# Top-expert selection: semaphores between the Vector engine, ScalarE and TensorE merged into the step counter, with a small Vector write after each step's wait

A Trainium2 kernel in raw Bass, reviewed for correctness before it was run.

## The reference

~~~python
import jax, jax.numpy as jnp
from jax import lax
import numpy as np
D_MODEL = 1024
BATCH = 1
SEQ = 1024
DEPTH = 1
D_MIX = D_MODEL
D_CONV = D_MIX // 2
CONV_GROUPS = 8
CONV_WIDTH = 31
D_HGRN = D_MIX - D_CONV
HGRN_HEADS = 4
HGRN_HEAD_DIM = D_HGRN // HGRN_HEADS
HGRN_CHUNK = 64
D_IN = 2 * D_CONV + 4 * D_HGRN
PEER_HEADS = 8
PEER_KEY_DIM = 256
PEER_N_KEYS = 128
PEER_N_EXPERTS = PEER_N_KEYS * PEER_N_KEYS
PEER_TOPK = 16
PEER_BLOCK = 128
EPS = 1e-6
kernel_name = "hybrid_conv_hgrn2_peer_block"
def rmsnorm(x, g):
    xf = x.astype(jnp.float32)
    xf = xf * lax.rsqrt(jnp.mean(xf * xf, axis=-1, keepdims=True) + EPS)
    return (xf * g.astype(jnp.float32)).astype(x.dtype)
def conformer_conv(a, gate, conv_w, conv_b, norm_g, norm_b):
    bsz, s, _ = a.shape
    h = a * jax.nn.sigmoid(gate)
    h = lax.conv_general_dilated(
        h, conv_w[:, None, :].astype(h.dtype), window_strides=(1,),
        padding=[(CONV_WIDTH - 1, 0)],
        dimension_numbers=('NWC', 'WIO', 'NWC'),
        feature_group_count=D_CONV) + conv_b.astype(h.dtype)
    hf = h.astype(jnp.float32).reshape(bsz, s, CONV_GROUPS, D_CONV // CONV_GROUPS)
    mu = jnp.mean(hf, axis=-1, keepdims=True)
    var = jnp.mean(jnp.square(hf - mu), axis=-1, keepdims=True)
    hf = ((hf - mu) * lax.rsqrt(var + EPS)).reshape(bsz, s, D_CONV)
    hf = hf * norm_g.astype(jnp.float32) + norm_b.astype(jnp.float32)
    return jax.nn.silu(hf).astype(a.dtype)
def _hgrn2_chunk(state, inp):
    q, k, v, log_f = inp
    b = jnp.cumsum(log_f, axis=2)
    inter = jnp.einsum('bhtk,bhkv->bhtv', q * jnp.exp(b), state)
    tri = jnp.tril(jnp.ones((HGRN_CHUNK, HGRN_CHUNK), dtype=bool))
    diff = b[:, :, :, None, :] - b[:, :, None, :, :]
    decay = jnp.exp(jnp.where(tri[:, :, None], diff, -jnp.inf))
    scores = jnp.einsum('bhtk,bhsk,bhtsk->bhts', q, k, decay)
    intra = jnp.einsum('bhts,bhsv->bhtv', scores, v)
    b_last = b[:, :, -1, :]
    state = (jnp.exp(b_last)[..., None] * state
             + jnp.einsum('bhsk,bhsv->bhkv', k * jnp.exp(b_last[:, :, None, :] - b), v))
    return state, inter + intra
def hgrn2(q_in, f_in, i_in, g_in, lb, norm_g):
    bsz, s, _ = q_in.shape
    shp = (bsz, s, HGRN_HEADS, HGRN_HEAD_DIM)
    lbh = lb.reshape(HGRN_HEADS, HGRN_HEAD_DIM)
    z = f_in.astype(jnp.float32).reshape(shp)
    f = lbh + (1.0 - lbh) * jax.nn.sigmoid(z)
    log_f = jnp.log(f)
    k = (1.0 - lbh) * jax.nn.sigmoid(-z)
    q = jax.nn.silu(q_in.astype(jnp.float32)).reshape(shp)
    v = i_in.astype(jnp.float32).reshape(shp)
    nc = s // HGRN_CHUNK
    def to_chunks(t):
        return t.reshape(bsz, nc, HGRN_CHUNK, HGRN_HEADS, HGRN_HEAD_DIM).transpose(1, 0, 3, 2, 4)
    state0 = jnp.zeros((bsz, HGRN_HEADS, HGRN_HEAD_DIM, HGRN_HEAD_DIM), jnp.float32)
    _, o = lax.scan(_hgrn2_chunk, state0,
                    (to_chunks(q), to_chunks(k), to_chunks(v), to_chunks(log_f)))
    o = o.transpose(1, 0, 3, 2, 4).reshape(shp)
    o = o * lax.rsqrt(jnp.mean(o * o, axis=-1, keepdims=True) + EPS)
    o = o.reshape(bsz, s, D_HGRN) * norm_g.astype(jnp.float32)
    o = o * jax.nn.silu(g_in.astype(jnp.float32))
    return o.astype(q_in.dtype)
def peer(xn, w_query, sub_keys, u_tab, v_tab):
    bsz, s, d = xn.shape
    xt = xn.reshape(-1, d)
    t = xt.shape[0]
    q = (xt @ w_query).reshape(t, PEER_HEADS, 2, PEER_KEY_DIM // 2)
    sc = jnp.einsum('thpd,hpnd->thpn', q, sub_keys).astype(jnp.float32)
    s1, i1 = lax.top_k(sc[:, :, 0], PEER_TOPK)
    s2, i2 = lax.top_k(sc[:, :, 1], PEER_TOPK)
    cand = (s1[..., :, None] + s2[..., None, :]).reshape(t, PEER_HEADS, PEER_TOPK * PEER_TOPK)
    top_s, ci = lax.top_k(cand, PEER_TOPK)
    experts = (jnp.take_along_axis(i1, ci // PEER_TOPK, axis=-1) * PEER_N_KEYS
               + jnp.take_along_axis(i2, ci % PEER_TOPK, axis=-1))
    gate = jax.nn.softmax(top_s, axis=-1).astype(xn.dtype)
    nb = t // PEER_BLOCK
    def block(args):
        xb, eb, gb = args
        u = u_tab[eb]
        act = jax.nn.gelu(jnp.einsum('thkd,td->thk', u, xb), approximate=False)
        return jnp.einsum('thk,thkd->td', gb * act, v_tab[eb])
    y = lax.map(block, (xt.reshape(nb, PEER_BLOCK, d),
                        experts.reshape(nb, PEER_BLOCK, PEER_HEADS, PEER_TOPK),
                        gate.reshape(nb, PEER_BLOCK, PEER_HEADS, PEER_TOPK)))
    return y.reshape(bsz, s, d)
def setup_inputs(seed: int = 0) -> dict:
    key = jax.random.key(seed)
    ks = jax.random.split(key, 16)
    f32 = jnp.float32
    nrm = lambda k, shp, sc: jax.random.normal(k, shp, f32) * sc
    return {
        "x": jax.random.normal(ks[0], (BATCH, SEQ, D_MODEL), f32),
        "norm_mix_g": 1.0 + nrm(ks[1], (DEPTH, D_MODEL), 0.02),
        "w_in": nrm(ks[2], (DEPTH, D_MODEL, D_IN), D_MODEL ** -0.5),
        "conv_w": nrm(ks[3], (DEPTH, CONV_WIDTH, D_CONV), CONV_WIDTH ** -0.5),
        "conv_b": nrm(ks[4], (DEPTH, D_CONV), 0.02),
        "conv_norm_g": 1.0 + nrm(ks[5], (DEPTH, D_CONV), 0.02),
        "conv_norm_b": nrm(ks[6], (DEPTH, D_CONV), 0.02),
        "hgrn_lb_logits": nrm(ks[7], (DEPTH + 1, D_HGRN), 0.1),
        "hgrn_norm_g": 1.0 + nrm(ks[8], (DEPTH, D_HGRN), 0.02),
        "w_out": nrm(ks[9], (DEPTH, D_MIX, D_MODEL), D_MIX ** -0.5),
        "norm_ffn_g": 1.0 + nrm(ks[10], (DEPTH, D_MODEL), 0.02),
        "peer_w_query": nrm(ks[11], (DEPTH, D_MODEL, PEER_HEADS * PEER_KEY_DIM), D_MODEL ** -0.5),
        "peer_sub_keys": nrm(ks[12], (DEPTH, PEER_HEADS, 2, PEER_N_KEYS, PEER_KEY_DIM // 2),
                             (PEER_KEY_DIM // 2) ** -0.5),
        "peer_u": nrm(ks[13], (DEPTH, PEER_N_EXPERTS, D_MODEL), D_MODEL ** -0.5),
        "peer_v": nrm(ks[14], (DEPTH, PEER_N_EXPERTS, D_MODEL), 0.5),
        "final_norm_g": 1.0 + nrm(ks[15], (D_MODEL,), 0.02),
    }
def reference(x, norm_mix_g, w_in, conv_w, conv_b, conv_norm_g, conv_norm_b, hgrn_lb_logits,
              hgrn_norm_g, w_out, norm_ffn_g, peer_w_query, peer_sub_keys, peer_u, peer_v,
              final_norm_g):
    lb_all = jnp.cumsum(jax.nn.softmax(hgrn_lb_logits.astype(jnp.float32), axis=0), axis=0)
    splits = [D_CONV, 2 * D_CONV, 2 * D_CONV + D_HGRN, 2 * D_CONV + 2 * D_HGRN,
              2 * D_CONV + 3 * D_HGRN]
    h = x
    for l in range(DEPTH):
        xn = rmsnorm(h, norm_mix_g[l])
        proj = xn @ w_in[l]
        a, a_gate, qh, fh, ih, gh = jnp.split(proj, splits, axis=-1)
        y_conv = conformer_conv(a, a_gate, conv_w[l], conv_b[l], conv_norm_g[l], conv_norm_b[l])
        y_hgrn = hgrn2(qh, fh, ih, gh, lb_all[l], hgrn_norm_g[l])
        h = h + jnp.concatenate([y_conv, y_hgrn], axis=-1) @ w_out[l]
        h = h + peer(rmsnorm(h, norm_ffn_g[l]), peer_w_query[l], peer_sub_keys[l],
                     peer_u[l], peer_v[l])
    return rmsnorm(h, final_norm_g)
_drawn_inputs = setup_inputs
def setup_inputs(seed=0):
    import zlib
    import numpy as np
    out = dict(_drawn_inputs(seed))
    spreads = {}
    factors = {}
    for name, (base, spread) in spreads.items():
        noise = np.random.default_rng([zlib.crc32(name.encode()), seed]).standard_normal(out[name].shape)
        drawn = base * np.exp(spread * noise) if base else spread * noise
        out[name] = __import__('jax').numpy.asarray(drawn.astype(out[name].dtype))
    for name, factor in factors.items():
        out[name] = (out[name] * factor).astype(out[name].dtype)
    return out
~~~

## The kernel before

This version passed the check below.

Parts that the change does not touch are left out, as marked.

~~~python
from contextlib import ExitStack
import concourse.bass as bass
from concourse import mybir
from concourse.bass import ds
P = 128
T = 1024
D = 1024
TB = T // P
KC = D // P
HALF = 512
NH = T // HALF
CG = 4
TAPS = 31
PAD = TAPS - 1
GROUP = 64
CHUNK = 64
LEVELS = 6
HEADS = 8
HP = 2 * HEADS
NK = 128
TOPK = 16
SEL = HEADS * TOPK
GT = 32
CPG = 4
GROUPS = NK // CPG
EPS = 1e-6
NEG = -3.0e38
ALU = mybir.AluOpType
ACT = mybir.ActivationFunctionType
# ... lines 30 to 33 left out
AX = mybir.AxisListType
PAR = {}
# ... lines 36 to 40 left out
NPAR = _at
# ... lines 42 to 99 left out
def hybrid_block(nc, x, const_f, const_b, const_m, params, w_stream, w_v, w_out, w_q, keys, u_t, v_t,
                 final_g, out, gates):
    top = ExitStack()
    with top:
        def sb(ctx, name, shape, dt):
            return ctx.enter_context(nc.sbuf_tensor(name, shape, dt))
        def sems(name):
            return top.enter_context(nc.semaphore(name))
        psum = top.enter_context(nc.psum_tensor("psum", [P, 8, HALF], F32))
# ... lines 109 to 162 left out
def mixer(nc, ctx, sb, sems, psum, xn, y, ident, group_mean, head_mean, restart, cm, param, lbs,
          w_stream, w_v):
    W_SLOTS = 2
# ... lines 166 to 188 left out
    F_PAIRS, GATE_PAIRS, A_PAIRS, Q_PAIRS, G_PAIRS = (0, 2), (2, 4), (4, 6), (6, 8), (8, 10)
# ... lines 190 to 316 left out
    LV = LEVELS
# ... lines 318 to 430 left out
                pe.wait_ge(kt_ok, n)
                for hh in range(CG):
                    last = pe.transpose(bank(2)[:, hh, :], k_end[:, hh, :], ident)
                last.then_inc(kt_mm, 1)
                pe.wait_ge(kt_ok, n + 1)
                pe.wait_ge(s_ok, 2 * n)
                for c in range(2):
                    r = slice(c * CHUNK, (c + 1) * CHUNK)
                    for hh in range(CG):
                        last = pe.matmul(bank(3 + c)[:, hh, :], k_end_t[r, hh, :], v_blk[r, hh, :],
                                         start=True, stop=True)
                    last.then_inc(u_mm, 1)
                pe.wait_ge(sc_ok, n * (LV + 1) + (LV + 1))
                pe.wait_ge(o_ok, n)
                for hh in range(CG):
                    pe.matmul(bank(5)[:, hh, :], v_blk[:, hh, :], att[:, hh, :], start=(hh == 0), stop=False,
                              skip_group_check=True)
                pe.wait_ge(q_mul, n * (LV + 1) + (LV + 1))
                for c in range(2):
                    pe.wait_ge(s_ok, 2 * n + c)
                    for hh in range(CG):
                        last = pe.matmul(bank(5)[:, hh, c * CHUNK:(c + 1) * CHUNK], state[c][:, hh, :],
                                         q_beg[:, hh, c * CHUNK:(c + 1) * CHUNK], start=False,
                                         stop=(c == 1), skip_group_check=True)
                    last.then_inc(o_mm, 1)
    rt = xn[:, :, :].rearrange("p a (b n) -> p (a b) n", b=2)
    yt = y[:, :, :].rearrange("p a (b n) -> p (a b) n", b=2)
    N = 2 * 2 * CG
    CV = 2 * CG
    mean_mm, mean_ok, sq_ok, ms_mm = sems("cn_mean_mm"), sems("cn_mean_ok"), sems("cn_sq"), sems("cn_ms_mm")
    ms_ok, rt_ok, rc_ok, ya_ok = sems("cn_ms_ok"), sems("cn_rt"), sems("cn_rc"), sems("cn_ya")
    mix_done = sems("mix_done")
    with nc.Block() as blk:
        @blk.tensor
        def _(pe):
            with pe.Fori(0, CV // 4) as i:
                for j in range(4):
                    pe.wait_ge(mean_ok, 4 * i)
                    pe.matmul(psum[:, j, :], group_mean, yt[:, ds(4 * i + j, 1), :].rearrange("p a n -> p (a n)"),
                              start=True, stop=True).then_inc(mean_mm, 1)
            with pe.Fori(0, N // 4) as i:
                for j in range(4):
                    pe.wait_ge(sq_ok, 4 * i + j + 1)
                    pe.wait_ge(ms_ok, 4 * i)
                    sq = rt[:, ds(4 * i + j, 1), :].rearrange("p a n -> p (a n)")
                    pe.matmul(psum[:, j, :], group_mean, sq, start=True, stop=True)
                    pe.matmul(psum[:, 4 + j, :], head_mean, sq, start=True, stop=True).then_inc(ms_mm, 1)
        @blk.scalar
        def _(act):
            with act.Fori(0, N) as i:
                act.wait_ge(mean_ok, CV)
                act.activation(rt[:, ds(i, 1), :], yt[:, ds(i, 1), :], ACT.Square).then_inc(sq_ok, 1)
            with act.Fori(0, N) as i:
                act.wait_ge(ms_ok, i + 1)
                act.activation(rt[:, ds(i, 1), :], rt[:, ds(i, 1), :], ACT.Sqrt).then_inc(rt_ok, 1)
            g, b = param("conv_g"), param("conv_nb")
            for c in range(CG):
                act.wait_ge(ya_ok, 2 * c + 2)
                act.activation(y[:, c, :], y[:, c, :], ACT.Silu, scale=g[:, c:c + 1],
                               bias=b[:, c:c + 1]).then_inc(mix_done, 1)
        @blk.vector
        def _(dve):
            with dve.Fori(0, CV // 4) as i:
                for j in range(4):
                    dve.wait_ge(mean_mm, 4 * i + j + 1)
                    a = yt[:, ds(4 * i + j, 1), :].rearrange("p a n -> p (a n)")
                    dve.tensor_tensor(a, a, psum[:, j, :], ALU.subtract).then_inc(mean_ok, 1)
            for first, base in ((0, 0), (CV // 4, 4)):
                with dve.Fori(first, first + CV // 4) as i:
                    for j in range(4):
                        dve.wait_ge(ms_mm, 4 * i + j + 1)
                        dve.tensor_scalar(rt[:, ds(4 * i + j, 1), :].rearrange("p a n -> p (a n)"),
                                          psum[:, base + j, :], EPS, None, ALU.add).then_inc(ms_ok, 1)
            with dve.Fori(0, N) as i:
                dve.wait_ge(rt_ok, i + 1)
                a = rt[:, ds(i, 1), :]
                dve.reciprocal(a, a).then_inc(rc_ok, 1)
            with dve.Fori(0, N) as i:
                dve.wait_ge(rc_ok, i + 1)
                a = yt[:, ds(i, 1), :]
                dve.tensor_tensor(a, a, rt[:, ds(i, 1), :], ALU.mult).then_inc(ya_ok, 1)
            g = param("hgrn_g")
            for c in range(CG):
                dve.wait_ge(ya_ok, CV + 2 * c + 2)
                dve.scalar_tensor_tensor(out=y[:, CG + c, :], in0=y[:, CG + c, :], scalar=g[:, c:c + 1],
                                         in1=gte[:, c, :], op0=ALU.mult, op1=ALU.mult)
def project_out(nc, ctx, sb, sems, psum, y, h_acc, x, w_out):
    wo = sb(ctx, "wo", [P, KC, D], F32)
    wo_in, x_in, o_mm, h_ok = sems("wo_in"), sems("x_in"), sems("wo_mm"), sems("h_ok")
    with nc.Block() as blk:
        @blk.sync
        def _(sp):
            sp.dma_start(wo[:, :, :], w_out.rearrange("(k p) n -> p k n", p=P)).then_inc(wo_in, 16)
            sp.dma_start(h_acc[:, :, :], x.rearrange("(t p) n -> p t n", p=P)).then_inc(x_in, 16)
        @blk.tensor
        def _(pe):
            pe.wait_ge(wo_in, 16)
            for i in range(2 * TB):
                t, h = i // 2, i % 2
                if i >= 8:
                    pe.wait_ge(h_ok, i - 7)
                for k in range(KC):
                    last = pe.matmul(psum[:, i % 8, :], y[:, k, t * P:(t + 1) * P],
                                     wo[:, k, h * HALF:(h + 1) * HALF], start=(k == 0), stop=(k == KC - 1))
                last.then_inc(o_mm, 1)
        @blk.vector
        def _(dve):
            dve.wait_ge(x_in, 16)
            for i in range(2 * TB):
                t, h = i // 2, i % 2
                dve.wait_ge(o_mm, i + 1)
                a = h_acc[:, t, h * HALF:(h + 1) * HALF]
                dve.tensor_tensor(a, a, psum[:, i % 8, :], ALU.add).then_inc(h_ok, 1)
def queries(nc, ctx, sb, sems, psum, xn2, xh, xl, w_q, keys, scores):
    wr = sb(ctx, "wq_ring", [P, 2, D], F32)
    qt = sb(ctx, "qt", [P, 2, T], F32)
    kt = sb(ctx, "kt", [P, HP, NK], F32)
    k_in = sems("keys_in")
    w_in = [sems(f"wq_in{s}") for s in range(2)]
    q_mm = [sems(f"q_mm{b}") for b in range(4)]
    q_ok = [sems(f"q_ok{b}") for b in range(4)]
    s_mm = [sems(f"s_mm{b}") for b in range(4)]
    s_ok = [sems(f"s_ok{b}") for b in range(4)]
    hi_ok = sems("xh_ok")
    lo_ok = sems("xl_ok")
    with nc.Block() as blk:
        @blk.sync
        def _(sp):
            sp.dma_start(kt[:, :, :], keys).then_inc(k_in, 16)
            with sp.Fori(0, HP // 2) as pair:
                for s in range(2):
                    sp.wait_ge(q_mm[2 * s + 1], pair)
                    sp.dma_start(wr[:, s, :], w_q[ds(pair * 2 + s, 1), :, :].rearrange(
                        "a p n -> (a p) n")).then_inc(w_in[s], 16)
        @blk.tensor
        def _(pe):
            pe.wait_ge(k_in, 16)
            with pe.Fori(0, HP // 2) as pair:
                for s in range(2):
                    pe.wait_ge(w_in[s], 16 * pair + 16)
                    for h in range(NH):
                        b = 2 * s + h
                        pe.wait_ge(q_ok[b], pair)
                        for k in range(KC):
                            last = pe.matmul(psum[:, b, :], wr[:, s, k * P:(k + 1) * P],
                                             xn2[:, k, h * HALF:(h + 1) * HALF],
                                             start=(k == 0), stop=(k == KC - 1))
                        last.then_inc(q_mm[b], 1)
                for s in range(2):
                    for h in range(NH):
                        b = 2 * s + h
                        pe.wait_ge(q_ok[b], pair + 1)
                        pe.wait_ge(s_ok[b], pair)
                        for j in range(4):
                            last = pe.matmul(psum[:, 4 + b, j * P:(j + 1) * P],
                                             qt[:, s, h * HALF + j * P:h * HALF + (j + 1) * P],
                                             kt[:, ds(2 * pair + s, 1), :].rearrange("p a n -> p (a n)"),
                                             start=True, stop=True)
                        last.then_inc(s_mm[b], 1)
        @blk.scalar
        def _(act):
            with act.Fori(0, HP // 2) as pair:
                for b in range(4):
                    act.wait_ge(q_mm[b], pair + 1)
                    act.wait_ge(s_mm[b], pair)
                    act.activation(qt[:, b // 2, (b % 2) * HALF:(b % 2 + 1) * HALF], psum[:, b, :],
                                   ACT.Copy).then_inc(q_ok[b], 1)
            for k in range(KC):
                act.activation(xh[:, k, :], xn2[:, k, :], ACT.Copy).then_inc(hi_ok, 1)
        @blk.gpsimd
        def _(pool):
            for k in range(KC):
                pool.wait_ge(hi_ok, k + 1)
                pool.tensor_tensor(xl[:, k, :], xn2[:, k, :], xh[:, k, :], ALU.subtract).then_inc(lo_ok, 1)
        @blk.vector
        def _(dve):
            with dve.Fori(0, HP // 2) as pair:
                for s in range(2):
                    for h in range(NH):
                        b = 2 * s + h
                        dve.wait_ge(s_mm[b], pair + 1)
                        dve.tensor_copy(scores[:, 4 * h:4 * h + 4, ds(2 * pair + s, 1), :].rearrange(
                            "p t a n -> p t (a n)"),
                            psum[:, 4 + b, :].rearrange("p (t n) -> p t n", t=4)).then_inc(s_ok[b], 1)
def top_experts(nc, ctx, sb, sems, psum, scores, ident, iota16, sel_t):
    sc = sb(ctx, "tk_sc", [P, HP, NK], F32)
    rest = sb(ctx, "tk_rest", [P, HP, NK], F32)
    best = sb(ctx, "tk_best", [P, HP, TOPK], F32)
    bidx = sb(ctx, "tk_bidx", [P, HP, TOPK], U32)
    bidf = sb(ctx, "tk_bidf", [P, HP, TOPK], F32)
    cand = sb(ctx, "tk_cand", [P, HEADS, TOPK * TOPK], F32)
    crest = sb(ctx, "tk_crest", [P, HEADS, TOPK * TOPK], F32)
    tops = sb(ctx, "tk_tops", [P, HEADS, TOPK], F32)
    ci = sb(ctx, "tk_ci", [P, HEADS, TOPK], U32)
    cab = sb(ctx, "tk_cab", [P, 2, SEL], U32)
    cabf = sb(ctx, "tk_cabf", [P, 2, SEL], F32)
    hit = sb(ctx, "tk_hit", [P, 2, SEL, TOPK], F32)
    sel = sb(ctx, "tk_sel", [P, 3, SEL], F32)
    ex = sb(ctx, "tk_ex", [P, HEADS, TOPK], F32)
    es = sb(ctx, "tk_es", [P, 2, HEADS], F32)
    sc_in, step, e_in, e_ok = sems("tk_in"), sems("tk_step"), sems("tk_e_in"), sems("tk_e_ok")
    picked, found = sems("tk_picked"), sems("tk_found")
    sel_ok, tp, tp_ok = sems("tk_sel_ok"), sems("tk_tp"), sems("tk_tp_ok")
    STEPS = 16
    with nc.Block() as blk:
        @blk.scalar
        def _(act):
            with act.Fori(0, TB) as n:
                act.wait_ge(step, STEPS * n + 0)
                act.activation(sc[:, :, :], scores[:, ds(n, 1), :, :].rearrange("p a h n -> p (a h) n"),
                               ACT.Copy).then_inc(sc_in, 1)
                act.wait_ge(e_in, n + 1)
                act.activation(ex[:, :, :], ex[:, :, :], ACT.Exp).then_inc(e_ok, 1)
                act.wait_ge(tp, n + 1)
                act.activation(sel_t[:, :, ds(n * P, P)], psum[:, 0, 0:3 * P].rearrange("p (a t) -> p a t", a=3),
                               ACT.Copy).then_inc(tp_ok, 1)
        @blk.vector
        def _(dve):
            with dve.Fori(0, TB) as n:
                done = [0]
                def then(ins):
                    done[0] += 1
                    ins.then_inc(step, 1)
                    dve.wait_ge(step, STEPS * n + done[0])
                dve.wait_ge(sc_in, n + 1)
                for h in range(HP):
                    last = dve.max(best[:, h, 0:8], sc[:, h, :])
                then(last)
                for h in range(HP):
                    dve.match_replace(rest[:, h, :], best[:, h, 0:8], sc[:, h, :], NEG)
                    last = dve.max_index(bidx[:, h, 0:8], best[:, h, 0:8], sc[:, h, :])
                then(last)
                for h in range(HP):
                    last = dve.max(best[:, h, 8:16], rest[:, h, :])
                then(last)
                for h in range(HP):
                    last = dve.max_index(bidx[:, h, 8:16], best[:, h, 8:16], rest[:, h, :])
                then(last)
                two = best[:, :, :].rearrange("p (h a) k -> p h a k", a=2)
                a = two[:, :, 0:1, :].rearrange("p h a k -> p h k a").to_broadcast([P, HEADS, TOPK, TOPK])
                b = two[:, :, 1:2, :].to_broadcast([P, HEADS, TOPK, TOPK])
                dve.tensor_copy(bidf[:, :, :], bidx[:, :, :])
                then(dve.tensor_tensor(cand[:, :, :].rearrange("p h (a b) -> p h a b", a=TOPK), a, b, ALU.add))
                for h in range(HEADS):
                    last = dve.max(tops[:, h, 0:8], cand[:, h, :])
                then(last)
                for h in range(HEADS):
                    dve.match_replace(crest[:, h, :], tops[:, h, 0:8], cand[:, h, :], NEG)
                    last = dve.max_index(ci[:, h, 0:8], tops[:, h, 0:8], cand[:, h, :])
                then(last)
                for h in range(HEADS):
                    last = dve.max(tops[:, h, 8:16], crest[:, h, :])
                then(last)
                for h in range(HEADS):
                    last = dve.max_index(ci[:, h, 8:16], tops[:, h, 8:16], crest[:, h, :])
                then(last)
                cflat = ci[:, :, :].rearrange("p h k -> p (h k)")
                dve.tensor_scalar(cab[:, 0, :], cflat, 4, None, ALU.logical_shift_right)
                then(dve.tensor_scalar(cab[:, 1, :], cflat, TOPK - 1, None, ALU.bitwise_and))
                then(dve.tensor_copy(cabf[:, :, :], cab[:, :, :]))
                for i in range(2):
                    rank = cabf[:, i, :].rearrange("p (k a) -> p k a", a=1).to_broadcast([P, SEL, TOPK])
                    last = dve.tensor_tensor(hit[:, i, :, :], rank, iota16.rearrange(
                        "p (a k) -> p a k", a=1).to_broadcast([P, SEL, TOPK]), ALU.is_equal)
                last.then_inc(picked, 1)
                then(dve.tensor_tensor(ex[:, :, :], tops[:, :, :],
                                       tops[:, :, 0:1].to_broadcast([P, HEADS, TOPK]), ALU.subtract))
                dve.engine_nop().then_inc(e_in, 1)
                dve.wait_ge(e_ok, n + 1)
                then(dve.reduce_sum(es[:, 0, :], ex[:, :, :], AX.X))
                then(dve.reciprocal(es[:, 1, :], es[:, 0, :]))
                dve.wait_ge(tp, n)
                then(dve.tensor_tensor(sel[:, 2, :].rearrange("p (h k) -> p h k", h=HEADS), ex[:, :, :],
                                       es[:, 1, :].rearrange("p (h a) -> p h a", a=1).to_broadcast(
                                           [P, HEADS, TOPK]), ALU.mult))
                dve.wait_ge(found, n + 1)
                then(dve.reduce_sum(sel[:, 0:2, :], hit[:, :, :, :], AX.X))
                dve.engine_nop().then_inc(sel_ok, 1)
                assert done[0] == STEPS
        @blk.gpsimd
        def _(pool):
            with pool.Fori(0, TB) as n:
                pool.wait_ge(picked, n + 1)
                for i in range(2):
                    for h in range(HEADS):
                        idx = bidf[:, 2 * h + i:2 * h + i + 1, :].to_broadcast([P, TOPK, TOPK])
                        a = hit[:, i, h * TOPK:(h + 1) * TOPK, :]
                        last = pool.tensor_tensor(a, a, idx, ALU.mult)
                last.then_inc(found, 1)
        @blk.tensor
        def _(pe):
            with pe.Fori(0, TB) as n:
                pe.wait_ge(sel_ok, n + 1)
                pe.wait_ge(tp_ok, n)
                for i in range(3):
                    last = pe.transpose(psum[:, 0, i * P:(i + 1) * P], sel[:, i, :], ident)
                last.then_inc(tp, 1)
def dense_gates(nc, ctx, sb, sems, psum, sel_t, iota128, gates):
    RING = 2
    NB = 4
    hot = sb(ctx, "hot", [P, RING, 4, 3, P], BF16)
    glo = sb(ctx, "glo", [P, T], F32)
    ghi = sb(ctx, "ghi", [P, T], BF16)
    tile = sb(ctx, "g_tile", [P, 2, NK, GT], F32)
    Q = GT // 4
    pre, hot_ok, g_mm, g_ok = sems("g_pre"), sems("hot_ok"), sems("g_mm"), sems("g_ok")
    g_st = [sems(f"g_st{i}") for i in range(2)]
    with nc.Block() as blk:
        @blk.vector
        def _(dve):
            dve.tensor_copy(ghi[:, :], sel_t[:, 2, :]).then_inc(pre, 1)
            dve.wait_ge(pre, 1)
            dve.tensor_tensor(glo[:, :], sel_t[:, 2, :], ghi[:, :], ALU.subtract).then_inc(pre, 1)
            dve.wait_ge(pre, 2)
            with dve.Fori(0, T // (4 * RING)) as i:
                for r in range(RING):
                    dve.wait_ge(g_mm, RING * i)
                    for j in range(4):
                        t = i * (4 * RING) + (4 * r + j)
                        i1 = sel_t[:, 0, ds(t, 1)]
                        i2 = sel_t[:, 1, ds(t, 1)]
                        dve.tensor_scalar(hot[:, r, j, 0, :], iota128, i1, None, ALU.is_equal)
                        dve.tensor_scalar(hot[:, r, j, 1, :], iota128, i2, sel_t[:, 2, ds(t, 1)],
                                          ALU.is_equal, ALU.mult)
                        last = dve.tensor_scalar(hot[:, r, j, 2, :], iota128, i2, glo[:, ds(t, 1)],
                                                 ALU.is_equal, ALU.mult)
                    last.then_inc(hot_ok, 1)
        @blk.tensor
        def _(pe):
            with pe.Fori(0, T // (4 * NB)) as i:
                for b in range(NB):
                    pe.wait_ge(hot_ok, NB * i + b + 1)
                    pe.wait_ge(g_ok, NB * i)
                    r = b % RING
                    for j in range(4):
                        for part in (1, 2):
                            last = pe.matmul(psum[:, b, j * P:(j + 1) * P], hot[:, r, j, 0, :],
                                             hot[:, r, j, part, :], start=(part == 1), stop=(part == 2))
                    last.then_inc(g_mm, 1)
        @blk.scalar
        def _(act):
            with act.Fori(0, T // (2 * GT)) as i:
                for u in range(2):
                    act.wait_ge(g_st[u], 16 * i)
                    for q in range(Q):
                        b = q % NB
                        act.wait_ge(g_mm, 2 * Q * i + u * Q + q + 1)
                        act.activation(tile[:, u, :, 4 * q:4 * q + 4].rearrange("p c t -> p t c"),
                                       psum[:, b, :].rearrange("p (t c) -> p t c", t=4),
                                       ACT.Copy).then_inc(g_ok, 1)
        @blk.sync
        def _(sp):
            with sp.Fori(0, T // (2 * GT)) as i:
                for u in range(2):
                    sp.wait_ge(g_ok, 2 * Q * i + (u + 1) * Q)
                    sp.dma_start(gates[ds(2 * i + u, 1), :, :].rearrange("a p n -> (a p) n"),
                                 tile[:, u, :, :].rearrange("p c t -> p (c t)")).then_inc(g_st[u], 16)
            for u in range(2):
                sp.wait_ge(g_st[u], 16 * T // (2 * GT))
def experts(nc, ctx, sb, sems, psum, xh, xl, h_acc, u_t, v_t, gates):
    uf = sb(ctx, "uf", [P, 2, D], F32)
    vf = sb(ctx, "vf", [P, 2, D], F32)
    uh = sb(ctx, "uh", [P, CPG, D], BF16)
    ul = sb(ctx, "ul", [P, CPG, D], BF16)
    vh = sb(ctx, "vh", [P, 2, CPG, D], BF16)
    vl = sb(ctx, "vl", [P, 2, CPG, D], BF16)
    gt = sb(ctx, "gt", [P, 2, T // GT, CPG, GT], F32)
    ge = sb(ctx, "ge", [P, 4, HALF], F32)
    wh = sb(ctx, "wh", [P, 2, CPG, T], BF16)
    wl = sb(ctx, "wl", [P, 2, CPG, T], BF16)
    AB = 4
    U = 2 * CPG
    O = 2 * TB
    u_in = [sems(f"u_in{s}") for s in range(2)]
    v_in = [sems(f"v_in{s}") for s in range(2)]
    g_in = [sems(f"gt_in{s}") for s in range(2)]
    u_hi, u_lo, v_hi, v_lo = sems("u_hi"), sems("u_lo"), sems("v_hi"), sems("v_lo")
    a_mm, a_ge, a_w, a_hi, a_lo = sems("a_mm"), sems("a_ge"), sems("a_w"), sems("a_hi"), sems("a_lo")
    y_mm, y_ok = sems("y_mm"), sems("y_ok")
    FREE_STAGE, FREE_GE, FREE_W, FREE_Y, FREE_BANK = 2, 4, U, O, 4
    def slots(eng, slot):
        slot(0, 0)
        with eng.Fori(0, GROUPS // 2 - 1) as i:
            slot(2 * i + 1, 1)
            slot(2 * i + 2, 0)
        slot(GROUPS - 1, 1)
    def is_last(g):
        return isinstance(g, int) and g == GROUPS - 1
    def is_first(g):
        return isinstance(g, int) and g == 0
    with nc.Block() as blk:
        @blk.sync
        def _(sp):
            def load_gates(g, par):
                sp.wait_ge(a_w, g * U)
                sp.dma_start(gt[:, par, :, :, :].rearrange("p b c t -> p b (c t)"),
                             gates.rearrange("b p (g n) -> g p b n", g=GROUPS)[ds(g, 1), :, :, :].rearrange(
                                 "g p b n -> (g p) b n")).then_inc(g_in[par], 16)
            def load(stage, table, arrived, split, g, c):
                sp.wait_ge(split, g * CPG + (c + 1))
                sp.dma_start(stage[:, c % 2, :], table[ds(g * CPG + c, 1), :, :].rearrange(
                    "a p n -> (a p) n")).then_inc(arrived[c % 2], 16)
            def slot(g, par):
                if not is_last(g):
                    load_gates(g + 1, 1 - par)
                for c in range(CPG):
                    load(vf, v_t, v_in, v_lo, g, c)
                    if not is_last(g):
                        load(uf, u_t, u_in, u_lo, g + 1, c)
            load_gates(0, 0)
            for c in range(CPG):
                load(uf, u_t, u_in, u_lo, 0, c)
            slots(sp, slot)
        @blk.tensor
        def _(pe):
            def activations(g):
                for c in range(CPG):
                    pe.wait_ge(u_hi, g * CPG + (c + 1))
                    pe.wait_ge(u_lo, g * CPG + (c + 1) + FREE_STAGE)
                    for h in range(NH):
                        k = 2 * c + h
                        pe.wait_ge(a_ge, g * U + (k + 1))
                        cols = slice(h * HALF, (h + 1) * HALF)
                        for n in range(KC):
                            row = slice(n * P, (n + 1) * P)
                            a = psum[:, k % AB, :]
                            pe.matmul(a, uh[:, c, row], xh[:, n, cols], start=(n == 0), stop=False)
                            pe.matmul(a, uh[:, c, row], xl[:, n, cols], start=False, stop=False)
                            last = pe.matmul(a, ul[:, c, row], xh[:, n, cols], start=False, stop=(n == KC - 1))
                        last.then_inc(a_mm, 1)
            def outputs(g, par):
                pe.wait_ge(v_hi, g * CPG + CPG)
                pe.wait_ge(v_lo, g * CPG + (CPG + FREE_STAGE))
                pe.wait_ge(a_hi, g * U + U)
                pe.wait_ge(a_lo, g * U + (U + FREE_GE))
                for o in range(O):
                    rows, cols = slice((o // 2) * P, (o // 2 + 1) * P), slice((o % 2) * HALF, (o % 2 + 1) * HALF)
                    pe.wait_ge(y_ok, g * O + (o + 1))
                    for c in range(CPG):
                        a = psum[:, AB + o % 4, :]
                        pe.matmul(a, wh[:, par, c, rows], vh[:, par, c, cols], start=(c == 0), stop=False)
                        pe.matmul(a, wh[:, par, c, rows], vl[:, par, c, cols], start=False, stop=False)
                        last = pe.matmul(a, wl[:, par, c, rows], vh[:, par, c, cols], start=False,
                                         stop=(c == CPG - 1))
                    last.then_inc(y_mm, 1)
            pe.nop().then_inc(y_mm, FREE_Y)
            def slot(g, par):
                activations(g)
                if not is_first(g):
                    outputs(g - 1, 1 - par)
            slots(pe, slot)
            outputs(GROUPS - 1, 1)
        @blk.scalar
        def _(act):
            def split(stage, high, arrived, done, g, c):
                act.wait_ge(arrived[c % 2], g * (8 * CPG) + (16 * (c // 2) + 16))
                act.activation(high, stage[:, c % 2, :], ACT.Copy).then_inc(done, 1)
            def slot(g, par):
                for c in range(CPG):
                    for h in range(NH):
                        k = 2 * c + h
                        act.wait_ge(a_mm, g * U + (k + 1))
                        act.wait_ge(a_lo, g * U + (k + 1))
                        act.activation(ge[:, k % 4, :], psum[:, k % AB, :], ACT.Gelu).then_inc(a_ge, 1)
                        act.wait_ge(a_w, g * U + (k + 1 + FREE_W))
                        act.wait_ge(y_mm, g * O)
                        act.activation(wh[:, par, c, h * HALF:(h + 1) * HALF], ge[:, k % 4, :],
                                       ACT.Copy).then_inc(a_hi, 1)
                    split(vf, vh[:, par, c, :], v_in, v_hi, g, c)
                    if not is_last(g):
                        split(uf, uh[:, c, :], u_in, u_hi, g + 1, c)
            act.wait_ge(a_ge, FREE_GE)
            for c in range(CPG):
                split(uf, uh[:, c, :], u_in, u_hi, 0, c)
            slots(act, slot)
        @blk.gpsimd
        def _(pool):
            def low(stage, high, lo, highs, done, g, c):
                pool.wait_ge(highs, g * CPG + (c + 1))
                pool.tensor_tensor(lo, stage[:, c % 2, :], high, ALU.subtract).then_inc(done, 1)
            def slot(g, par):
                for c in range(CPG):
                    for h in range(NH):
                        k = 2 * c + h
                        pool.wait_ge(a_hi, g * U + (k + 1))
                        pool.tensor_tensor(wl[:, par, c, h * HALF:(h + 1) * HALF], ge[:, k % 4, :],
                                           wh[:, par, c, h * HALF:(h + 1) * HALF],
                                           ALU.subtract).then_inc(a_lo, 1)
                    low(vf, vh[:, par, c, :], vl[:, par, c, :], v_hi, v_lo, g, c)
                    if not is_last(g):
                        low(uf, uh[:, c, :], ul[:, c, :], u_hi, u_lo, g + 1, c)
            pool.engine_nop().then_inc(u_lo, FREE_STAGE)
            pool.engine_nop().then_inc(v_lo, FREE_STAGE)
            pool.engine_nop().then_inc(a_lo, FREE_GE)
            for c in range(CPG):
                low(uf, uh[:, c, :], ul[:, c, :], u_hi, u_lo, 0, c)
            slots(pool, slot)
        @blk.vector
        def _(dve):
# ... lines 930 to 944 left out
            def slot(g, par):
                weigh(g, par)
                if not is_first(g):
                    add(g - 1)
            dve.engine_nop().then_inc(a_ge, FREE_GE)
            dve.engine_nop().then_inc(a_w, FREE_W)
            dve.engine_nop().then_inc(y_ok, FREE_BANK)
            slots(dve, slot)
            add(GROUPS - 1)
# ... lines 954 to 1027 left out
def kernel(**inputs):
# ... lines 1029 to 1033 left out
    args = [nc.dram_tensor(n, a.shape, mybir.dt.from_np(a.dtype), kind="ExternalInput").ap()
            for n, a in arrays.items()]
    args.append(nc.dram_tensor("out_0_dram", (T, D), F32, kind="ExternalOutput").ap())
    args.append(nc.dram_tensor("gates_dram", (T // GT, P, NK * GT), F32, kind="Internal").ap())
# ... lines 1038 to 1041 left out
~~~

## The change

The selection stage drops the two semaphores `tk_e_in` and `tk_sel_ok`, along with the engine no-ops that raised them. ScalarE and TensorE now wait on the Vector engine's own progress counter `step`, at 12 per trip for the softmax exponent and at 16 per trip for the transposes. After each Vector wait in `then`, and after the wait for the new scores, a one-column memset of a scratch tile takes the wait, so the real work starts one engine instruction later. The selection arithmetic is unchanged.

~~~diff
--- before.py
+++ after.py
@@ -627,20 +627,22 @@
     hit = sb(ctx, "tk_hit", [P, 2, SEL, TOPK], F32)
     sel = sb(ctx, "tk_sel", [P, 3, SEL], F32)
     ex = sb(ctx, "tk_ex", [P, HEADS, TOPK], F32)
     es = sb(ctx, "tk_es", [P, 2, HEADS], F32)
-    sc_in, step, e_in, e_ok = sems("tk_in"), sems("tk_step"), sems("tk_e_in"), sems("tk_e_ok")
+    sc_in, step, e_ok = sems("tk_in"), sems("tk_step"), sems("tk_e_ok")
     picked, found = sems("tk_picked"), sems("tk_found")
-    sel_ok, tp, tp_ok = sems("tk_sel_ok"), sems("tk_tp"), sems("tk_tp_ok")
+    tp, tp_ok = sems("tk_tp"), sems("tk_tp_ok")
+    spare = sb(ctx, "tk_spare", [P, 1], F32)
     STEPS = 16
+    EXP_IN = 12
     with nc.Block() as blk:
         @blk.scalar
         def _(act):
             with act.Fori(0, TB) as n:
                 act.wait_ge(step, STEPS * n + 0)
                 act.activation(sc[:, :, :], scores[:, ds(n, 1), :, :].rearrange("p a h n -> p (a h) n"),
                                ACT.Copy).then_inc(sc_in, 1)
-                act.wait_ge(e_in, n + 1)
+                act.wait_ge(step, STEPS * n + EXP_IN)
                 act.activation(ex[:, :, :], ex[:, :, :], ACT.Exp).then_inc(e_ok, 1)
                 act.wait_ge(tp, n + 1)
                 act.activation(sel_t[:, :, ds(n * P, P)], psum[:, 0, 0:3 * P].rearrange("p (a t) -> p a t", a=3),
                                ACT.Copy).then_inc(tp_ok, 1)
@@ -651,9 +653,11 @@
                 def then(ins):
                     done[0] += 1
                     ins.then_inc(step, 1)
                     dve.wait_ge(step, STEPS * n + done[0])
+                    dve.memset(spare[:, :], 0.0)
                 dve.wait_ge(sc_in, n + 1)
+                dve.memset(spare[:, :], 0.0)
                 for h in range(HP):
                     last = dve.max(best[:, h, 0:8], sc[:, h, :])
                 then(last)
                 for h in range(HP):
@@ -694,9 +698,9 @@
                         "p (a k) -> p a k", a=1).to_broadcast([P, SEL, TOPK]), ALU.is_equal)
                 last.then_inc(picked, 1)
                 then(dve.tensor_tensor(ex[:, :, :], tops[:, :, :],
                                        tops[:, :, 0:1].to_broadcast([P, HEADS, TOPK]), ALU.subtract))
-                dve.engine_nop().then_inc(e_in, 1)
+                assert done[0] == EXP_IN
                 dve.wait_ge(e_ok, n + 1)
                 then(dve.reduce_sum(es[:, 0, :], ex[:, :, :], AX.X))
                 then(dve.reciprocal(es[:, 1, :], es[:, 0, :]))
                 dve.wait_ge(tp, n)
@@ -704,9 +708,8 @@
                                        es[:, 1, :].rearrange("p (h a) -> p h a", a=1).to_broadcast(
                                            [P, HEADS, TOPK]), ALU.mult))
                 dve.wait_ge(found, n + 1)
                 then(dve.reduce_sum(sel[:, 0:2, :], hit[:, :, :, :], AX.X))
-                dve.engine_nop().then_inc(sel_ok, 1)
                 assert done[0] == STEPS
         @blk.gpsimd
         def _(pool):
             with pool.Fori(0, TB) as n:
@@ -719,9 +722,9 @@
                 last.then_inc(found, 1)
         @blk.tensor
         def _(pe):
             with pe.Fori(0, TB) as n:
-                pe.wait_ge(sel_ok, n + 1)
+                pe.wait_ge(step, STEPS * n + STEPS)
                 pe.wait_ge(tp_ok, n)
                 for i in range(3):
                     last = pe.transpose(psum[:, 0, i * P:(i + 1) * P], sel[:, i, :], ident)
                 last.then_inc(tp, 1)
~~~

## The check

The check is the build for the chip, then a run in the instruction-level simulator with its race detector on. The run must end, and the outputs must be finite and agree with the reference within bounds. The ways it can end:

A. it passes
B. a data race: two accesses to the same memory (SBUF, PSUM or DRAM) that nothing orders, a PSUM bank conflict among them
C. a semaphore race: a wait that different increments can meet, or an increment or clear that is not ordered with a wait and can change what the wait sees
D. deadlock or hang: instructions wait on each other for ever, whether the build finds the cycle, the simulator stops, or the run times out
E. NaN or inf turns up in an output or on the way
F. wrong values: finite, but they differ from the reference by more than the check allows
G. a read of memory that was never written or still holds another tile's data, or an access out of bounds
H. the build refuses the kernel: no space, an operand or instruction that the hardware rules do not allow, or a check of the builder such as low-precision accumulation
I. the chip stops the program with an error

## The review, before the run

**Step counts.** The `then` calls in one trip are:
- 1 to 4: maxima and indices over the keys.
- 5: `cand`.
- 6 to 9: maxima and indices over the candidates.
- 10: `cab`.
- 11: `cabf`.
- 12: the `ex` subtraction.
- 13 and 14: `es` sum and reciprocal.
- 15: `sel[:, 2]`.
- 16: the reduction into `sel[:, 0:2]`.

So `EXP_IN = 12` and `STEPS = 16` are right, and both asserts hold at trace time. The memset carries no increment. Over eight trips `step` reaches 128.

**Exponent handshake.** ScalarE waits on `STEPS * n + EXP_IN`. That value is reached only when the `ex` subtraction of trip n completes. The Vector engine then stops at `dve.wait_ge(e_ok, n + 1)`, so `step` cannot pass 16n+12 before the Exp has run. No other engine raises `step`, so no foreign increment can meet the wait.

**Transpose handshake.** TensorE waits on `STEPS * n + STEPS`, raised by the reduction into `sel[:, 0:2]`. The write of `sel[:, 2]` is step 15, earlier on the same engine and already waited for. Overwriting `sel` in the next trip is held by `dve.wait_ge(tp, n)` before step 15. PSUM bank 0 is still guarded by `tp_ok` before TensorE writes and by `tp` before ScalarE reads.

**Deadlock.** ScalarE copies `sc`, waits for 12, runs Exp, waits for `tp`, evacuates, then waits for 16(n+1). The Vector engine needs `sc_in`, `e_ok`, `tp >= n` and `found`. Pool needs `picked`, raised before step 12. TensorE needs step 16 and the previous `tp_ok`. In trip 0 the thresholds are 12 for Exp, 16 for the transposes and 0 for the Vector engine's `tp` and for `tp_ok`. There is no cycle.

**Pool's part.** `hit` and `bidf` are still ordered by `picked` and `found`. Neither depends on the removed semaphores.

**The scratch tile, the least trusted place.** `spare` is written 17 times per trip and never read. Inside a trip, the memset after step k is followed by the instruction of step k+1. That instruction raises `step` and is waited for before the next memset. Its completion covers the earlier memset, the same in-order assumption by which `picked`, raised on the last instruction of a group, covers the earlier writes.

The trip boundary differs. The memset after step 16 is followed by the loop branch, `dve.wait_ge(sc_in, n + 1)` and the opening memset. The `sc` copy behind `sc_in` waited only for step 16, whose increment precedes the closing memset. Only Vector program order separates these two writes of the same bytes, at seven boundaries.

Both are memsets of the same [P, 1] tile with value 0.0 on one strict-FIFO engine, so the final bytes cannot differ. The Trainium skill's VectorE page warns about a read after a write on the same engine, and nothing reads `spare`. A detector that demands a semaphore even for a same-engine write after write would report this pair. No line of the code closes that.

**End of block.** The last memset has no increment, and its address may be reused by a later stage. The mixer's last `scalar_tensor_tensor` into `y` also has no increment, and TensorE reads `y` in the next block of a version that passed. So the block boundary orders it.

**Space and operands.** `spare` adds 4 bytes per partition before padding, against about 56 KiB of other tiles in this stage. The surrounding allocations are only partly visible, but so small an addition is unlikely to overflow. A float32 memset in SBUF is an ordinary Vector instruction. Two semaphores fewer are used.

**Numerics.** No arithmetic instruction or operand changed. `spare` feeds nothing, so values and finiteness stay as before.

Chances: A 68%, B 22%, C 3%, D 2%, E 0.5%, F 1.5%, G 0.5%, H 2%, I 0.5%.

Forecast: A.

## The result

The version failed with a data race.

~~~text
RaceCondition: Single-core race (core 0)
WRITE(tk_spare) without proper synchronization with prior op WRITE(tk_spare) which is DVE instruction #870, but this WRITE is only synchronized with DVE instructions through #869.
Prior Instruction I-2666 : DVE Memset wait:S[tk_step]>=R[DVE_tmp_2663] out=[dt.float32@tk_spare_set:[[1, 128], [1, 1]]] mode=Const constant=0 
Current Instruction I-2465 : DVE Memset wait:S[tk_in]>=R[DVE_tmp_2462] out=[dt.float32@tk_spare_set:[[1, 128], [1, 1]]] mode=Const constant=0 
~~~

## The repair

A later version passed the same check. Against the failing version:

~~~diff
--- before.py
+++ after.py
@@ -625,19 +625,19 @@
     cab = sb(ctx, "tk_cab", [P, 2, SEL], U32)
     cabf = sb(ctx, "tk_cabf", [P, 2, SEL], F32)
     hit = sb(ctx, "tk_hit", [P, 2, SEL, TOPK], F32)
     sel = sb(ctx, "tk_sel", [P, 3, SEL], F32)
     ex = sb(ctx, "tk_ex", [P, HEADS, TOPK], F32)
     es = sb(ctx, "tk_es", [P, 2, HEADS], F32)
     sc_in, step, e_ok = sems("tk_in"), sems("tk_step"), sems("tk_e_ok")
     picked, found = sems("tk_picked"), sems("tk_found")
     tp, tp_ok = sems("tk_tp"), sems("tk_tp_ok")
-    spare = sb(ctx, "tk_spare", [P, 1], F32)
+    spare = sb(ctx, "tk_spare", [P, 2], F32)
     STEPS = 16
     EXP_IN = 12
     with nc.Block() as blk:
         @blk.scalar
         def _(act):
             with act.Fori(0, TB) as n:
                 act.wait_ge(step, STEPS * n + 0)
                 act.activation(sc[:, :, :], scores[:, ds(n, 1), :, :].rearrange("p a h n -> p (a h) n"),
                                ACT.Copy).then_inc(sc_in, 1)
@@ -648,21 +648,21 @@
                                ACT.Copy).then_inc(tp_ok, 1)
         @blk.vector
         def _(dve):
             with dve.Fori(0, TB) as n:
                 done = [0]
                 def then(ins):
                     done[0] += 1
                     ins.then_inc(step, 1)
                     dve.wait_ge(step, STEPS * n + done[0])
-                    dve.memset(spare[:, :], 0.0)
+                    dve.memset(spare[:, 0:1], 0.0)
                 dve.wait_ge(sc_in, n + 1)
-                dve.memset(spare[:, :], 0.0)
+                dve.memset(spare[:, 1:2], 0.0)
                 for h in range(HP):
                     last = dve.max(best[:, h, 0:8], sc[:, h, :])
                 then(last)
                 for h in range(HP):
                     dve.match_replace(rest[:, h, :], best[:, h, 0:8], sc[:, h, :], NEG)
                     last = dve.max_index(bidx[:, h, 0:8], best[:, h, 0:8], sc[:, h, :])
                 then(last)
                 for h in range(HP):
                     last = dve.max(best[:, h, 8:16], rest[:, h, :])
~~~

## Which parts matter

Each of these was run through the same check:

- only the part of the repair at lines 634 to 634 (from `spare = sb(ctx, "tk_spare", [P, 1], F32)`) of the failing version: failed with a data race, as before
- only the part of the repair at lines 657 to 659 (from `dve.memset(spare[:, :], 0.0)`) of the failing version: was refused by the build ("IndexError: slice (Some(1), Some(2), None) for dimension 1 is out of range [0, 1] for [128, 1] /   line 1041, in kernel: hybrid_block(nc, *args) /   line 156, in hybrid_block: top_experts(nc, tk, sb, sems, psum, scores, ident, iota16, sel_t)")

## Why

**The fault.** One trip of the Vector loop in `top_experts` writes `spare` 17 times: once after `dve.wait_ge(sc_in, n + 1)` and once after the wait inside each of the 16 `then` calls. All 17 writes are `dve.memset(spare[:, :], 0.0)`, so they cover the same bytes. None of them carries an increment. Within this loop a memset can therefore be known complete only through the increment of a later Vector instruction.

Within a trip this works. The memset after step k is followed by the instruction or instructions of step k+1. The last of these raises `step`, and `dve.wait_ge(step, STEPS * n + done[0])` waits for it before the next memset. The opening memset is covered by step 1 in the same way.

At the trip boundary it does not work:
1. The reduction into `sel[:, 0:2]` is step 16 of trip n and brings `step` to 16(n+1).
2. The Vector engine waits for that value and issues the closing memset.
3. ScalarE, in trip n+1, waits on `STEPS * n + 0` with its own n one higher. That is the same 16(n+1), so it copies `sc` and raises `sc_in`.
4. The Vector engine meets `dve.wait_ge(sc_in, n + 1)` and issues the opening memset of trip n+1.

The wait in item 4 leads back only to the step-16 reduction. The closing memset comes after that reduction, and no increment follows it before the opening memset.

The message agrees. The prior write waits on `tk_step` and the current one on `tk_in`. The current write is "only synchronized with DVE instructions through #869", and the prior one is #870, the very next Vector instruction. Read this way, #869 is the step-16 reduction and #870 the closing memset. The prior instruction has the higher number (I-2666 against I-2465), as fits a pair that crosses the back edge of the loop. With `TB = 8` there are seven such boundaries. The message does not say which one was caught.

**The repair.** `spare` becomes `[P, 2]`. The memset in `then` writes `spare[:, 0:1]` and the opening memset writes `spare[:, 1:2]`. Then:
- Column 1 is written once a trip, and all 16 waited steps lie between two such writes.
- The closing write of column 0 is next met by the memset after step 1 of the following trip, behind a wait for that step's increment.

Both edits are needed. With the wider tile alone, `spare[:, :]` still names the same bytes at both places, and the run failed with the race as before. With the slices alone, the build refused `1:2` on a tile of one column.

**Cure or silence.** The repair adds no wait. The closing and opening memsets are still unordered, but they no longer share bytes, so no order is needed. That is a real removal of the conflict, though no data ever hung on it: in the code shown nothing reads `spare`, and every write stores 0.0.

The exponent wait, `EXP_IN` and the removal of `tk_e_in` play no part at the trip boundary. The removal of `tk_sel_ok` does bear on it. The no-op `dve.engine_nop().then_inc(sel_ok, 1)` stood after the step-16 `then`, so with the new memsets it would have followed the closing memset. TensorE waited on `sel_ok`, ScalarE waits on `tp` before its next `sc` copy, and the opening memset waits on `sc_in`, so that chain would have led back past the closing memset. The repair does not bring the no-op back; it separates the bytes, and the later version passed.

**Not settled.** No run above shows whether dropping just one of the two boundary memsets, or keeping the `sel_ok` no-op and TensorE's wait on it, would also pass (not run).

## On a chip

By the code shown, only the checker objects: both writes store 0.0 and nothing reads `spare`, so either order leaves the same bytes and no value can change. The Trainium skill's page "VectorE: DVE Perf Modes" measures harm from an unwaited same-engine read after a write, but there is no such read here.

## The review in hindsight

The review found the very pair: "Only Vector program order separates these two writes of the same bytes, at seven boundaries." It traced `sc_in` back to step 16 correctly and named the scratch tile as the least trusted place. It then chose A, with 22% on B.

The review gave too much weight to "Both are memsets of the same [P, 1] tile with value 0.0 on one strict-FIFO engine, so the final bytes cannot differ." That sentence is true, but it answers whether results change. A race detector asks whether overlapping accesses are ordered. The review named a detector that would report the pair, but judged it more likely that program order on one engine would count as order.

The code gave a hint against that. `then` follows each step with `dve.wait_ge(step, STEPS * n + done[0])`, a wait by the Vector engine on its own progress, which program order would make needless. Most of these waits stand before a read of what the step wrote, so for two writes they are a hint and not a proof. The review's own closing words on the pair, "No line of the code closes that.", pointed to B.

## What to carry to other kernels

When a scratch write is added to a loop, follow its last write in one trip to its first write in the next and name the increment that covers the earlier one. An increment on the instruction before a write says nothing about that write. In this check two unordered writes of the same bytes on one engine were a data race even though both stored the same constant and nothing read them. Giving the two writes separate bytes removes the conflict between them, provided the tile is widened together with the slices; the next write of each piece must still be checked for an increment that covers the earlier one. When a no-op that raises a semaphore at the end of a trip is removed, check which earlier writes its increment would have covered.
